# A change to a kernel

A Trainium2 kernel in raw Bass. Each change is traced through the code before it is run; then its result is given, and at the end why.

## The inputs

From the reference program:

~~~python
D_MODEL = 1024
BATCH = 1
SEQ = 512
DEPTH = 1
DEC_BATCH = 1
DEC_SEQ = 64
PAST_LEN = 512
CHUNK = 64
MIX_WIDTH = D_MODEL
R_WIDTH = MIX_WIDTH // 2
R_HEAD = 64
R_HEADS = R_WIDTH // R_HEAD
DECAY_LORA = 64
AAA_LORA = 64
GATE_LORA = 128
R_PROJ = 3 * R_WIDTH + DECAY_LORA + AAA_LORA + GATE_LORA
R_GN_EPS = R_HEAD * 1e-5
M_WIDTH = MIX_WIDTH - R_WIDTH
M_HEADDIM = 64
M_HEADS = M_WIDTH // M_HEADDIM
M_GROUPS = 2
M_STATE = 64
CONV_W = 4
CONV_DIM = M_WIDTH + 2 * M_GROUPS * M_STATE
M_PROJ = M_WIDTH + CONV_DIM + M_HEADS
IN_PROJ = R_PROJ + M_PROJ
N_KEYS = 128
N_EXPERTS = N_KEYS * N_KEYS
P_HEADS = 8
P_QDIM = 256
P_TOPK = 16
PEER_BLOCK = 256
NORM_EPS = 1e-6
kernel_name = 'hymba_rwkv7_mamba2_peer_stream_step'
~~~

The reference program's inputs, by name, type and shape:

~~~text
x_prompt: float32 [1, 512, 1024]
x_sample: float32 [1, 64, 1024]
state_rwkv_shift: float32 [1, 1, 1792]
state_rwkv_wkv: float32 [1, 1, 8, 64, 64]
state_mamba_conv: float32 [1, 1, 3, 768]
state_mamba_ssm: float32 [1, 1, 8, 64, 64]
norm1_w: float32 [1, 1024]
w_in: float32 [1, 1024, 3080]
rwkv_mu: float32 [1, 1792]
rwkv_w0: float32 [1, 512]
rwkv_w2: float32 [1, 64, 512]
rwkv_a0: float32 [1, 512]
rwkv_a2: float32 [1, 64, 512]
rwkv_g2: float32 [1, 128, 512]
rwkv_k_k: float32 [1, 512]
rwkv_k_a: float32 [1, 512]
rwkv_r_k: float32 [1, 8, 64]
rwkv_ln_w: float32 [1, 512]
rwkv_ln_b: float32 [1, 512]
mamba_conv_w: float32 [1, 4, 768]
mamba_conv_b: float32 [1, 768]
mamba_dt_bias: float32 [1, 8]
mamba_A_log: float32 [1, 8]
mamba_D: float32 [1, 8]
mamba_norm_w: float32 [1, 512]
w_out: float32 [1, 1024, 1024]
norm2_w: float32 [1, 1024]
peer_w_q: float32 [1, 1024, 2048]
peer_sub_keys: float32 [1, 2, 128, 128]
peer_u: float32 [1, 16384, 1024]
peer_v: float32 [1, 16384, 1024]
final_norm_w: float32 [1024]
~~~

## The kernel

This version passes the check below. Parts that the changes do not touch are left out, as marked.

~~~python
from contextlib import ExitStack
import numpy as np
import concourse.bass as bass
from concourse import mybir
F32 = mybir.dt.float32
F32R = mybir.dt.float32r
U32 = mybir.dt.uint32
ALU = mybir.AluOpType
ACT = mybir.ActivationFunctionType
AX_X = mybir.AxisListType.X
P = 128
D_MODEL = 1024
# ... lines 13 to 17 left out
R_WIDTH = 512
M_WIDTH = 512
HEADS = 8
HD = 64
# ... lines 22 to 82 left out
def bc(ap, axis, shape):
    return ap.unsqueeze(axis).broadcast_to(shape)
# ... lines 85 to 89 left out
    def __init__(self, core, ctx, name, x=None):
# ... lines 91 to 105 left out
    def sem(self, name):
        return self.ctx.enter_context(self.nc.semaphore(name))
# ... lines 108 to 111 left out
        self.sem, self.n = sem, 0
# ... lines 113 to 119 left out
class Gemm:
    def __init__(self, core, ctx, name, acts, count, dram, banks=(0, 1, 2, 3)):
        self.acts = acts
        self.core, self.count, self.dram, self.banks = core, count, dram, banks
# ... lines 124 to 135 left out
    def split_high(self, act, c):
# ... lines 137 to 139 left out
        act.activation(self.wh[:, c % 2, :], self.raw[:, c % 3, :], ACT.Copy).then_inc(self.high, 1)
# ... lines 141 to 144 left out
    def multiply(self, pe, c, ready=None):
# ... lines 146 to 151 left out
        for half, dt in order:
            if ready is not None and half == 0:
                pe.wait_ge(ready[0], ready[1] + dt + 1)
            cols, w = slice(half * HALF, (half + 1) * HALF), slice(dt * P, (dt + 1) * P)
# ... lines 156 to 160 left out
class Norm:
    def __init__(self, core, ctx, name, acts, which, halves, bank, sq=None):
        self.acts = acts
        self.core, self.which, self.halves, self.b = core, which, halves, bank
# ... lines 165 to 172 left out
        core, ctx, name = self.core, self.ctx, self.name
# ... lines 174 to 195 left out
    def act_high(self, act):
        for dt in range(DT):
            act.wait_ge(self.scaled, self.b9 + dt + 2)
            act.activation(self.acts.hi[:, dt, :], self.y[:, dt % 2, :], ACT.Copy).then_inc(self.high, 1)
    def dve(self, dve):
        dve.wait_ge(self.summed, self.b8 + DT)
        for half in range(2):
            cols = slice(half * HALF, (half + 1) * HALF)
# ... lines 204 to 231 left out
def project_in(core, following):
    nc, a = core.nc, core.a
    with ExitStack() as ctx:
# ... lines 235 to 263 left out
        with nc.Block() as block:
# ... lines 265 to 313 left out
            def _(act):
# ... lines 315 to 330 left out
                for c in range(NCT):
                    act.wait_ge(gemm.done, c + 1)
                    a0, a1 = gemm.out(c, 0), gemm.out(c, 1)
                    n1 = SEQ - HALF
                    if c < RT:
# ... lines 336 to 338 left out
                        act.activation(row[:, SEQ + 1:SEQ + 2], shift_in[:, c:c + 1], ACT.Copy)
                        act.activation(row[:, 1:1 + HALF], a0, ACT.Copy)
                        act.activation(row[:, 1 + HALF:1 + SEQ], a1[:, 0:n1], ACT.Copy)
                        act.activation(row[:, SEQ + 2:], a1[:, n1:], ACT.Copy).then_inc(gemm.taken, 1)
                    elif c < RT + XT_:
# ... lines 344 to 348 left out
                        act.activation(row[:, g + SEQ:g + SEQ + g], cst[:, x, :], ACT.Copy)
                        act.activation(row[:, g:g + HALF], a0, ACT.Copy)
                        act.activation(row[:, g + HALF:g + SEQ], a1[:, 0:n1], ACT.Copy)
                        act.activation(row[:, g + SEQ + g:], a1[:, n1:], ACT.Copy).then_inc(gemm.taken, 1)
                        if x >= 1:
                            silu(x - 1)
                    elif c < RT + XT_ + ZT:
# ... lines 356 to 359 left out
                        act.activation(out[:, c % 3, HALF:TOK], a1, ACT.Silu).then_inc(gemm.taken, 1)
                    else:
                        act.activation(dts[:, 0, 0:HALF], a0[0:8, :], ACT.Identity, bias=dtp[:, 0:1]).then_inc(dtc, 1)
                        act.activation(dts[:, 0, HALF:], a1[0:8, :], ACT.Identity, bias=dtp[:, 0:1]).then_inc(gemm.taken, 1)
                        act.wait_ge(gemm.taken, NCT)
                        link(act.activation(dts[:, 1, :], dts[:, 0, :], ACT.Abs))
                        link(act.activation(dts[:, 2, :], dts[:, 1, :], ACT.Exp, scale=-1.0))
# ... lines 367 to 370 left out
            def _(dve):
# ... lines 372 to 386 left out
                for x in range(XT_):
                    c = RT + x
                    dve.wait_ge(gemm.taken, c + 1)
                    row = px[:, x % 2, :]
                    dve.tensor_copy(conv_out[:, x, 0, :], row[:, SEQ:SEQ + CONV_W - 1]).then_inc(tails, 1)
                    link(dve.tensor_scalar(tmp[:, 0, :], row[:, 0:XWIN], cw[:, x, 0:1], None, ALU.mult))
                    if x >= 1:
                        dve.wait_ge(silued, x)
                    link(dve.scalar_tensor_tensor(out=tmp[:, 1, :], in0=row[:, 1:1 + XWIN], scalar=cw[:, x, 1:2],
                                                  in1=tmp[:, 0, :], op0=ALU.mult, op1=ALU.add))
                    link(dve.scalar_tensor_tensor(out=tmp[:, 0, :], in0=row[:, 2:2 + XWIN], scalar=cw[:, x, 2:3],
                                                  in1=tmp[:, 1, :], op0=ALU.mult, op1=ALU.add))
                    dve.scalar_tensor_tensor(out=tmp[:, 1, :], in0=row[:, 3:3 + XWIN], scalar=cw[:, x, 3:4],
                                             in1=tmp[:, 0, :], op0=ALU.mult, op1=ALU.add).then_inc(conved, 1)
                    dve.wait_ge(conved, x + 1)
                    dve.tensor_copy(conv_out[:, x, 1, :], row[:, XWIN:XWIN + CONV_W - 1]).then_inc(mixed, 1)
                dve.wait_ge(mixed, RT + XT_)
                dve.wait_ge(dtc, 2)
                link(dve.tensor_scalar(dts[:, 0, :], dts[:, 0, :], 0.0, None, ALU.max))
# ... lines 406 to 416 stand in the diff
                j = i + {"A": 1, "Y": 0, "S": 0, "C": -1}[name[0]]
                if 0 <= j < NT:
                    parts.append((name, j))
        parts.append(("B5", i))
    return parts + [(f"C{n}", NT - 1) for n in range(1, 5)]
def last_level(i):
    return LEVELS if TILES[i][1] == P else LEVELS - 1
def mixer_jobs():
    jobs = []
    for part, i in tile_parts():
        one = {
            "A1": [("k", "act"), ("w", "dve"), ("a", "dve"), ("r", "act"), ("v", "act"), ("g", "act"),
                   ("mb", "act"), ("mx", "act"), ("mz", "act")],
            "A2": [("cinc", "act"), ("cexc", "act"), ("dec", "act"), ("cs", "dve"), ("cb0", "dve"), ("cb1", "dve")],
            "A4": [("cst0", "dve"), ("cst1", "dve")],
            "B1": [("bT", "act"), ("kT", "act"), ("aT", "act"), ("rT", "act")]
                  + [(f"{name}{e}", "dve") for name in ("ab", "m") for e in range(2)]
                  + [(f"al{e}", "act") for e in range(2) if TILES[i][1] == P],
            "S1": [("ak0", "dve"), ("ak1", "dve")],
            "S2": [("rb0", "dve"), ("rb1", "dve")],
            "S3": [("rk0", "act"), ("rk1", "act")],
            "B5": [("y", "act"), ("om", "act"), ("u", "act"), ("o", "act"), ("s", "dve")],
            "C4": [("or", "act")],
        }.get(part, [])
        if part[0] == "L":
# ... lines 442 to 444 left out
            one += {1: [("yo0", "dve"), ("yo1", "dve")], 2: [("yd", "dve")], 3: [("st", "dve")]}.get(n, [])
        jobs += [(name, i, taker) for name, taker in one]
    return jobs
class Banks:
    def __init__(self, core, jobs):
        self.core = core
        self.done = core.sem("banks_done")
        self.taken = {"act": core.sem("banks_taken_act"), "dve": core.sem("banks_taken_dve")}
        self.number, self.order, count = {}, [], {"act": 0, "dve": 0}
        for n, (name, i, taker) in enumerate(jobs):
            count[taker] += 1
            self.number[name, i] = n
            self.order.append((self.taken[taker], count[taker]))
# ... lines 458 to 470 left out
    def wait_taken(self, eng, name, i):
        eng.wait_ge(*self.order[self.number[name, i]])
def mix(core, params, om):
    nc, a = core.nc, core.a
    with ExitStack() as ctx:
# ... lines 476 to 480 left out
        wa = sb("wa_sigmoid", P, 2, R_WIDTH)
        einc, eneg, eexc = (sb(n, P, HEADS, HD) for n in ("e_inc", "e_neg", "e_exc"))
        dec2 = sb("decay_cols", P, 2, 4, 2)
        kk, km = sb("kk", P, HEADS, HD), sb("k_mod", P, HEADS, HD)
        bh2, kh2 = (sb(n, P, 2, R_WIDTH) for n in ("b_hat", "k_hat"))
        ah, rh = (sb(n, P, R_WIDTH) for n in ("a_hat", "r_hat"))
        bT, kT, aT, rT = (sb(n, P, 4, P) for n in ("b_hatT", "k_hatT", "a_hatT", "r_hatT"))
# ... lines 488 to 492 left out
        s0d = sb("s_mid_pairs", P, 4, 2, HD)
        st = sb("wkv_states", P, 5, 4, HD)
        us = sb("u_sol", P, HEADS, HD)
        os_ = sb("o_tok", P, HEADS, HD)
        t0, t1, t4 = (sb(n, P, HEADS, HD) for n in ("tmp_a", "bonus_prod", "bonus_v"))
        ys = t0
# ... lines 499 to 510 left out
        ym, t2 = sb("y_mamba", P, HEADS, HD), sb("tmp_c", P, HEADS, HD)
        t5 = sb("state_tmp", P, 4, HD)
        msmall = sb("msmall", P, 4, HEADS)
        pm_in, xbc_in = sb("pm_in", P, 2, RT, P), sb("xbc_in", P, 2, XT_, P)
        z_in, dt_in = sb("z_in", P, 2, ZT, P), sb("dt_in", 8, 2, 2, P)
        b = Banks(core, mixer_jobs())
        rows_in = [core.sem(f"tile_rows_in{n}") for n in range(2)]
        inner = core.sem("inner_acts")
        par_in = params.loaded
        zeroed = core.sem("states_zeroed")
        tanhs = core.sem("wa_sigmoids")
        states = core.sem("states_ready")
        hats = core.sem("hats")
        mt_rdy = core.sem("mT_ready")
        x_rdy, xt_rdy = core.sem("inv_first"), core.sem("invT_first")
        s0d_rdy = core.sem("s_mid_pairs_ready")
        exps = core.sem("exps_ready")
        dab_rdy = core.sem("dA_rows_ready")
        seg_exp = core.sem("segments_exp")
        l_rdy = core.sem("weights_ready")
        cse = core.sem("cs_exps")
# ... lines 532 to 537 stand in the diff
        bonus_sum = core.sem("bonus_summed")
        ksq = core.sem("key_squared")
        skip = core.sem("skip_ready")
        ysq = core.sem("mamba_squared")
        om_rdy, or_rdy = core.sem("mamba_out_ready"), core.sem("rwkv_out_ready")
        bonus, bonus_v = core.sem("bonus_products"), core.sem("bonus_times_v")
        yinv, ginv = core.sem("mamba_inverse_root"), core.sem("group_inverse_root")
        stored = core.sem("states_stored")
        into = [1, 0, 1, 2, 4]
        frm = [0, 1, 0, 1, 3]
        def b_over(eng, i):
            b.wait_taken(eng, "s", i)
            b.wait_taken(eng, "om", i)
            eng.wait_ge(states, i + 1)
            eng.wait_ge(bonus_v, i + 1)
        def a_over(eng, i):
            eng.wait_ge(hats, 4 * (i + 1))
            eng.wait_ge(l_rdy, 2 * (i + 1))
            eng.wait_ge(xdt_rdy, 2 * (i + 1))
            eng.wait_ge(bonus_sum, i + 1)
# ... lines 558 to 564 left out
        def b_fence(eng, i):
            if i:
                b_over(eng, i - 1)
        def run_parts(parts):
            for part, i in tile_parts():
                if part in parts:
                    parts[part](i, *TILES[i])
        def scale_outputs(eng, link, i, T):
# ... lines 573 to 576 left out
            link(eng.tensor_tensor(o, o, bc(small_b[0:T, 6, :], 2, [T, HEADS, HD]), ALU.mult))
# ... lines 578 to 581 left out
        with nc.Block() as block:
            @block.sync
            def _(sp):
# ... lines 585 to 592 left out
                sp.dma_start(st[:, 3, :, :], a["wkv_in"]).then_inc(par_in, 16)
# ... lines 594 to 599 left out
                sp.dma_start(a["wkv_out"][:, 0], st[:, 2, :, :]).then_inc(stored, 16)
                sp.dma_start(a["ssm_out"][:, 0], ht[:, 2, :, :]).then_inc(stored, 16)
                sp.dma_start(a["wkv_out"][:, 1], st[:, 4, :, :]).then_inc(stored, 16)
# ... lines 603 to 605 left out
            def _(pe):
# ... lines 607 to 622 left out
                def a1(i, tok, T, rc, xc):
# ... lines 624 to 641 left out
                def a2(i, tok, T, rc, xc):
# ... lines 643 to 645 left out
                    for name, m in (("cinc", C_DINC), ("cexc", C_DEXC)):
                        o = b.start(pe, name, i)
                        b.finish(pe.matmul(o[0:T, :], cst[0:T, m:m + T], wa[0:T, 0, :], start=True, stop=True))
                    o = b.start(pe, "dec", i)
                    for n in range(4):
                        ins = pe.matmul(o[:, 2 * n:2 * n + 2], wa[0:T, 0, n * P:(n + 1) * P],
# ... lines 652 to 659 left out
                    for g in range(2):
                        o = b.start(pe, f"cb{g}", i)
                        gs = slice(g * HD, (g + 1) * HD)
                        b.finish(pe.matmul(o[0:T, 0:T], xbi[gs, 4], xbi[gs, 5], start=True, stop=True))
                def a4(i, tok, T, rc, xc):
# ... lines 665 to 667 left out
                def scores(name, i, T, lhs, rhs):
                    o = [b.start(pe, f"{name}{e}", i) for e in range(2)]
                    for q in range(4):
                        for e in range(2):
                            es = slice(e * HD, (e + 1) * HD)
                            ins = pe.matmul(o[e][0:T, q * T:(q + 1) * T], lhs[es, q, 0:T], rhs[es, q, 0:T],
                                            start=True, stop=True)
                            if q == 3:
                                b.finish(ins)
                def blocks(name, i, T, lhs, rhs):
                    o = [b.start(pe, f"{name}{e}", i) for e in range(2)]
                    for q in range(4):
                        for e in range(2):
                            es = slice(e * HD, (e + 1) * HD)
                            for d in range(T // HALF_T):
                                ds = slice(d * HALF_T, (d + 1) * HALF_T)
                                ins = pe.matmul(o[e][ds, q * HALF_T:(q + 1) * HALF_T], lhs[es, q, ds], rhs[es, q, ds],
                                                start=True, stop=True)
                            if q == 3:
                                b.finish(ins)
                def by_block(o, T, lhs, rhs, at=0):
                    for q in range(4):
                        for d in range(T // HALF_T):
                            ds = slice(d * HALF_T, (d + 1) * HALF_T)
                            ins = pe.matmul(o[ds, at + q * HALF_T:at + (q + 1) * HALF_T], lhs[ds, q, :], rhs[ds, q, :],
# ... lines 693 to 699 stand in the diff
                        for q in range(4):
                            ins = pe.transpose(o[:, q * T:(q + 1) * T], src[0:T, q * P:(q + 1) * P], ident[0:T, 0:T])
                        b.finish(ins)
                    b.wait_taken(pe, "aT", i)
                    blocks("ab", i, T, bT, aT)
                    blocks("m", i, T, aT, bT)
                    if T == P:
                        lo, hi = slice(0, HALF_T), slice(HALF_T, P)
                        o = [b.start(pe, f"al{e}", i) for e in range(2)]
                        for q in range(4):
                            for e in range(2):
                                es = slice(e * HD, (e + 1) * HD)
                                ins = pe.matmul(o[e][lo, q * HALF_T:(q + 1) * HALF_T], bT[es, q, lo], aT[es, q, hi],
                                                start=True, stop=True)
                                if q == 3:
                                    b.finish(ins)
                def s1(i, tok, T, rc, xc):
                    scores("ak", i, T, kT, aT)
                def s2(i, tok, T, rc, xc):
                    b.wait_taken(pe, "rT", i)
                    scores("rb", i, T, bT, rT)
                def s3(i, tok, T, rc, xc):
                    scores("rk", i, T, kT, rT)
                def level(n):
                    def run(i, tok, T, rc, xc):
                        xbi = xbc_in[:, i % 2, :, 0:T]
                        for e in range(2):
                            if n == 1:
                                pe.wait_ge(x_rdy, 2 * i + e + 1)
                                pe.wait_ge(xt_rdy, 2 * i + e + 1)
                            else:
                                b.wait_taken(pe, f"x{n - 1}{e}", i)
                            b.finish(by_block(b.start(pe, f"q{n}{e}", i), T, mT[:, e], inv[:, e, 0]))
                        for e in range(2):
                            b.wait_taken(pe, f"q{n}{e}", i)
                            o = b.start(pe, f"x{n}{e}", i)
                            by_block(o, T, inv[:, e, 1], pq[:, e])
                            b.finish(by_block(o, T, pq[:, e], inv[:, e, 1], 4 * HALF_T))
                        if n == 1:
                            if i not in (0, 4):
                                b.wait_taken(pe, "st", i - 1)
                            for g in range(2):
                                gs = slice(g * HD, (g + 1) * HD)
                                o = b.start(pe, f"yo{g}", i)
                                b.finish(pe.matmul(o[0:T, 0:4 * HD], xbi[gs, 5], ht[gs, frm[i], :, :],
# ... lines 745 to 753 left out
                        if n == 3:
                            o = b.start(pe, "st", i)
                            for g in range(2):
                                gs = slice(g * HD, (g + 1) * HD)
# ... lines 758 to 761 left out
                def join(i, tok, T, rc, xc):
                    lo, hi = slice(0, HALF_T), slice(HALF_T, P)
# ... lines 764 to 775 left out
                def b5(i, tok, T, rc, xc):
                    vt, bh, kh = vt2[:, i % 2], bh2[:, i % 2], kh2[:, i % 2]
                    last = last_level(i)
                    pe.wait_ge(s0d_rdy, 2 * (i + 1))
                    cols = [slice(h * HD, (h + 1) * HD) for h in range(HEADS)]
                    def pair_state(o, lhs, q, first):
                        pe.matmul(o[0:T, q * P:(q + 1) * P], lhs[:, q, 0:T],
                                  s0d[:, q].rearrange("p e d -> p (e d)"), start=first, stop=False,
# ... lines 784 to 803 left out
                    outs("om", i, T, ym)
# ... lines 805 to 807 left out
                    for q in range(4):
                        pair_state(o, rT, q, q == 0)
# ... lines 810 to 835 left out
                run_parts({"A1": a1, "A2": a2, "A4": a4, "B1": b1, "S1": s1, "S2": s2, "S3": s3, "B5": b5, "C4": c4,
                           **{f"L{n}": level(n) for n in range(1, LEVELS)}, f"L{LEVELS}": join})
            @block.scalar
            def _(act):
                act.wait_ge(par_in, 7 * 16)
                def take(name, i, dst, cols, func=ACT.Copy, **kw):
# ... lines 842 to 845 left out
                def a1(i, tok, T, rc, xc):
# ... lines 847 to 853 left out
                    for n in range(2):
                        b.wait_taken(act, ("w", "a")[n], i)
                        act.activation(wa[0:T, n, :], wa[0:T, n, :], ACT.Sigmoid).then_inc(tanhs, 1)
                    take("r", i, rt[0:T], 512)
                    take("v", i, vt[0:T], 512)
                    take("g", i, gt[0:T], 512)
                    take("mb", i, mbt[0:T, :], P + 16)
                    take("mx", i, mxt[0:T], 512)
                    take("mz", i, mzt[0:T], 512)
                def a2(i, tok, T, rc, xc):
                    o = b.get(act, "cinc", i)
                    o3 = o[0:T, :].rearrange("p (h d) -> p h d", d=HD)
                    act.activation(eneg[0:T], o3, ACT.Exp, scale=-1.0).then_inc(exps, 1)
                    b.took(act.activation(einc[0:T], o3, ACT.Exp), "cinc", i)
                    take("cexc", i, eexc[0:T], 512, ACT.Exp)
                    take("dec", i, dec2[:, i % 2, :, :], 8, ACT.Exp)
                    b.wait_taken(act, "cs", i)
                    act.activation(ecs2[0:T, i % 2], csv[0:T], ACT.Exp).then_inc(cse, 1)
                    act.activation(hdec2[0:HD, i % 2, :], msmall[0:HD, 0, 0:4], ACT.Exp).then_inc(cse, 1)
                    act.activation(hdec2[HD:P, i % 2, :], msmall[HD:P, 0, 4:8], ACT.Exp).then_inc(cse, 1)
                    act.wait_ge(knorm_in, i + 1)
                    act.activation(small[0:T, 1, :], small[0:T, 0, :], ACT.Sqrt).then_inc(knorm, 1)
                def a4(i, tok, T, rc, xc):
                    for g in range(2):
                        b.wait_taken(act, f"cst{g}", i)
# ... lines 879 to 885 stand in the diff
                        if T == P:
                            take(f"al{e}", i, mL[:, e], 4 * HALF_T)
                def s3(i, tok, T, rc, xc):
                    for e in range(2):
                        take(f"rk{e}", i, rk[0:T, e, :, 0:T], 4 * T)
                def last_blocks(name, i, e, T):
                    o = b.get(act, name, i)[:, :].rearrange("p (x q t) -> p x q t", x=2, t=HALF_T)
                    if T == P:
                        act.activation(inv[0:HALF_T, e, 0], o[0:HALF_T, 0], ACT.Copy)
                    for d in range(T // HALF_T):
                        ds = slice(d * HALF_T, (d + 1) * HALF_T)
                        ins = act.activation(xt[ds, e, :, ds], o[ds, 1], ACT.Copy)
                    b.took(ins, name, i)
                def join(i, tok, T, rc, xc):
                    lo, hi = slice(0, HALF_T), slice(HALF_T, P)
                    for name, out, dst in ((f"q{LEVELS}", hi, pq[hi]), (f"x{LEVELS}", lo, xt[lo, :, :, hi])):
                        for e in range(2):
                            o = b.get(act, f"{name}{e}", i)[out, 0:4 * HALF_T].rearrange("p (q t) -> p q t", t=HALF_T)
                            b.took(act.activation(dst[:, e], o, ACT.Copy), f"{name}{e}", i)
                def level(n):
                    def run(i, tok, T, rc, xc):
                        for e in range(2):
                            if n < LEVELS - 1:
                                take(f"x{n}{e}", i, inv[0:T, e].rearrange("p x q t -> p (x q t)"), 8 * HALF_T)
                            else:
                                last_blocks(f"x{n}{e}", i, e, T)
# ... lines 912 to 917 stand in the diff
                        act.wait_ge(hats, 4 * (i + 1) + 2)
                    take("y", i, ys[0:T], 512)
                    take("om", i, om[:, 4:8, tok:tok + T], 4 * T)
                    take("u", i, us[0:T], 512)
                    take("o", i, os_[0:T], 512)
                def c2(i, tok, T, rc, xc):
                    act.wait_ge(gnorm_in, i + 1)
                    act.activation(small_b[0:T, 5, :], small_b[0:T, 4, :], ACT.Sqrt).then_inc(gnorm, 1)
                def c4(i, tok, T, rc, xc):
                    take("or", i, om[:, 0:4, tok:tok + T], 4 * T)
                run_parts({"A1": a1, "A2": a2, "A4": a4, "B1": b1, "S3": s3, "B5": b5, "C2": c2, "C4": c4,
                           **{f"L{n}": level(n) for n in range(1, LEVELS)}, f"L{LEVELS}": join})
            @block.gpsimd
            def _(pool):
                pool.memset(st[:, 0, :, :], 0.0).then_inc(zeroed, 1)
                pool.memset(ht[:, 0, :, :], 0.0).then_inc(zeroed, 1)
                pool.memset(s0d[:], 0.0).then_inc(zeroed, 1)
                pool.memset(xt[:], 0.0).then_inc(zeroed, 1)
                pool.wait_ge(par_in, 7 * 16)
                link = core.chains["pool"].on(pool)
                TT = pool.tensor_tensor
                def row(n, T):
                    return rows[0:T, n, :].rearrange("p (h d) -> p h d", d=HD)
                def per_head(ap, T):
                    return bc(ap, 2, [T, HEADS, HD])
                def a1(i, tok, T, rc, xc):
                    a_fence(pool, i)
                    b.wait_taken(pool, "k", i)
                    link(TT(kk[0:T], kt[0:T], row(2, T), ALU.mult))
                    TT(t0[0:T], kk[0:T], kk[0:T], ALU.mult).then_inc(ksq, 1)
                def a2(i, tok, T, rc, xc):
                    b.wait_taken(pool, "mb", i)
                    pool.tensor_copy(dab[0:T, :, 0:T], bc(mbt2[0:T, i % 2, P + 8:P + 16], 2, [T, HEADS, T])).then_inc(dab_rdy, 1)
                    b.wait_taken(pool, "mx", i)
                    TT(xdt2[0:T, i % 2], mxt2[0:T, i % 2], per_head(mbt2[0:T, i % 2, P:P + 8], T), ALU.mult).then_inc(xdt_rdy, 1)
                def a3(i, tok, T, rc, xc):
                    pool.wait_ge(kmod, i + 1)
                    b.wait_taken(pool, "r", i)
                    link(TT(t1[0:T], rt[0:T], km[0:T], ALU.mult))
                    TT(t1[0:T], t1[0:T], row(4, T), ALU.mult).then_inc(bonus, 1)
                    pool.wait_ge(cse, 3 * (i + 1))
# ... lines 959 to 965 stand in the diff
                        TT(x, x, bc(cst[0:T, C_IDB:C_IDB + HALF_T], 1, [T, 4, HALF_T]), ALU.add).then_inc(x_rdy, 1)
                def s3(i, tok, T, rc, xc):
                    for e in range(2):
                        b.wait_taken(pool, f"rk{e}", i)
                        x = rk[0:T, e, :, 0:T]
                        TT(x, x, bc(cst[0:T, C_TRI:C_TRI + T], 1, [T, 4, T]), ALU.mult).then_inc(rk_rdy, 1)
                def l1(i, tok, T, rc, xc):
                    TT(t2[0:T], mxt2[0:T, i % 2], per_head(heads_row[0:T, :], T), ALU.mult).then_inc(skip, 1)
                def y2(i, tok, T, rc, xc):
                    b.wait_taken(pool, "yd", i)
                    b.wait_taken(pool, "mz", i)
                    pool.wait_ge(skip, i + 1)
                    link(TT(ym[0:T], ym[0:T], t2[0:T], ALU.add))
# ... lines 979 to 987 stand in the diff
                        pool.wait_ge(or_rdy, i)
                    pool.wait_ge(bonus_sum, i + 1)
                    TT(t4[0:T], vt2[0:T, i % 2], per_head(bonus2[0:T, i % 2, :], T), ALU.mult).then_inc(bonus_v, 1)
                def c3(i, tok, T, rc, xc):
                    if i < NT - 1:
                        scale_outputs(pool, link, i, T)
                run_parts({"A1": a1, "A2": a2, "A3": a3, "B1": b1, "S3": s3, "L1": l1, "Y2": y2, "L5": l5, "B5": b5, "C3": c3})
            @block.vector
            def _(dve):
                link = core.chains["dve"].on(dve)
                dve.wait_ge(par_in, 7 * 16)
                dve.wait_ge(zeroed, 4)
                TT, STT, TS = dve.tensor_tensor, dve.scalar_tensor_tensor, dve.tensor_scalar
                def row(n, T):
                    return rows[0:T, n, :].rearrange("p (h d) -> p h d", d=HD)
                def h3(ap):
                    return ap.rearrange("p (h d) -> p h d", d=HD)
                def per_head(ap, T):
                    return bc(ap, 2, [T, HEADS, HD])
                def mask4(c, T):
                    return bc(cst[0:T, c:c + T], 1, [T, 4, T])
                def block_mask(c, T):
                    return bc(cst[0:T, c:c + HALF_T], 1, [T, 4, HALF_T])
                def in_blocks(name, i, T, dst, mask):
                    o = b.get(dve, name, i)[0:T, 0:4 * HALF_T].rearrange("p (q t) -> p q t", t=HALF_T)
                    b.took(TT(dst, o, block_mask(mask, T), ALU.mult), name, i)
                def q4(o, T):
                    return o[0:T, 0:4 * T].rearrange("p (q t) -> p q t", t=T)
                def a1(i, tok, T, rc, xc):
                    a_fence(dve, i)
                    for n, name in enumerate(("w", "a")):
                        o = b.get(dve, name, i)[0:T, :]
                        b.took(TT(wa[0:T, n, :], o, rows[0:T, n, :], ALU.add), name, i)
                def a2(i, tok, T, rc, xc):
                    dve.wait_ge(ksq, i + 1)
                    dve.tensor_reduce(small[0:T, 0, :], t0[0:T], AX_X, ALU.add).then_inc(knorm_in, 1)
                    dve.wait_ge(tanhs, 2 * (i + 1))
                    dve.wait_ge(knorm_in, i + 1)
                    b.wait_taken(dve, "k", i)
                    link(STT(out=t0[0:T], in0=h3(wa[0:T, 1, :]), scalar=1.0, in1=row(3, T), op0=ALU.subtract, op1=ALU.mult))
                    STT(out=km[0:T], in0=t0[0:T], scalar=1.0, in1=kt[0:T], op0=ALU.add, op1=ALU.mult).then_inc(kmod, 1)
                    dve.wait_ge(kmod, i + 1)
                def a2b(i, tok, T, rc, xc):
                    o = b.get(dve, "cs", i)
                    dve.tensor_copy(csv[0:T], o[0:T, 0:16].rearrange("p (a h) -> p a h", h=HEADS))
                    b.took(dve.tensor_copy(msmall[:, 0, :], o[:, 16:24]), "cs", i)
                    for g in range(2):
                        o = b.get(dve, f"cb{g}", i)
                        b.took(TT(cb[0:T, g, 0:T], o[0:T, 0:T], cst[0:T, C_TRI:C_TRI + T], ALU.mult), f"cb{g}", i)
                def a3(i, tok, T, rc, xc):
                    dve.wait_ge(knorm, i + 1)
# ... lines 1039 to 1045 stand in the diff
                def a4(i, tok, T, rc, xc):
                    b.wait_taken(dve, "cs", i)
                    for g in range(2):
                        o = b.get(dve, f"cst{g}", i)
                        for h in range(4):
                            ins = TS(seg2[0:T, i % 2, 4 * g + h, 0:T], o[0:T, h * T:(h + 1) * T],
                                     csv[0:T, 0, 4 * g + h:4 * g + h + 1], 0.0, ALU.subtract, ALU.min)
                        b.took(ins, f"cst{g}", i)
                    dve.wait_ge(bonus, i + 1)
                    dve.tensor_reduce(bonus2[0:T, i % 2, :], t1[0:T], AX_X, ALU.add).then_inc(bonus_sum, 1)
                def a5(i, tok, T, rc, xc):
                    b.wait_taken(dve, "dec", i)
                    b.wait_taken(dve, "r", i)
                    if i:
                        b.wait_taken(dve, "rT", i - 1)
                    STT(out=h3(ah[0:T, :]), in0=kk[0:T], scalar=-1.0, in1=eexc[0:T], op0=ALU.mult, op1=ALU.mult).then_inc(hats, 1)
                    TT(h3(rh[0:T, :]), rt[0:T], einc[0:T], ALU.mult).then_inc(hats, 1)
                    for g in range(2):
                        dve.wait_ge(seg_exp, 2 * i + g + 1)
                        b.wait_taken(dve, f"cb{g}", i)
                        sg = seg2[0:T, i % 2, 4 * g:4 * g + 4, 0:T]
                        TT(sg, sg, bc(cb[0:T, g, 0:T], 1, [T, 4, T]), ALU.mult).then_inc(l_rdy, 1)
# ... lines 1068 to 1077 stand in the diff
                    b.wait_taken(dve, "ab1", i)
# ... lines 1079 to 1084 stand in the diff
                        b.took(TT(dst[0:T, e, :, 0:T], o, mask4(mask, T), ALU.mult), f"{name}{e}", i)
                def s1(i, tok, T, rc, xc):
                    masked("ak", i, T, ak, C_MS)
                def s2(i, tok, T, rc, xc):
                    masked("rb", i, T, rb, C_TRI)
                def level(n):
                    def run(i, tok, T, rc, xc):
                        for e in range(2):
                            in_blocks(f"q{n}{e}", i, T, pq[0:T, e], C_LEV + n * HALF_T)
                        if n == 4:
                            dve.wait_ge(ysq, i + 1)
                            link(dve.tensor_reduce(msmall[0:T, 1, 0:2],
                                                   t2[0:T].rearrange("p (g h) d -> p g (h d)", g=2), AX_X, ALU.add))
                            TS(msmall[0:T, 2, 0:2], msmall[0:T, 1, 0:2], 1.0 / 256, NORM_EPS, ALU.mult,
                               ALU.add).then_inc(mnorm_in, 1)
                        if n == 5:
                            dve.wait_ge(mnorm, i + 1)
                            dve.reciprocal(msmall[0:T, 1, 0:2], msmall[0:T, 3, 0:2]).then_inc(yinv, 1)
                    return run
                def y1(i, tok, T, rc, xc):
                    for g in range(2):
                        o = b.get(dve, f"yo{g}", i)[0:T, 0:4 * HD]
                        b.took(TT(ym[0:T, 4 * g:4 * g + 4, :], h3(o),
                                  bc(ecs2[0:T, i % 2, 0, 4 * g:4 * g + 4], 2, [T, 4, HD]), ALU.mult), f"yo{g}", i)
                def y2(i, tok, T, rc, xc):
                    o = b.get(dve, "yd", i)[0:T, :]
                    b.wait_taken(dve, "yo1", i)
                    b.took(TT(ym[0:T], h3(o), ym[0:T], ALU.add), "yd", i)
                def y3(i, tok, T, rc, xc):
                    link(TT(t5[:], ht[:, frm[i]], bc(hdec2[:, i % 2, :], 2, [P, 4, HD]), ALU.mult))
                    o = b.get(dve, "st", i)[:, 0:4 * HD]
                    b.took(TT(ht[:, into[i]], h3(o), t5[:], ALU.add), "st", i)
                    b.wait_taken(dve, "st", i)
                def b5(i, tok, T, rc, xc):
                    o = b.get(dve, "s", i)[:, 0:4 * HD]
                    dve.wait_ge(s0d_rdy, 2 * (i + 1))
                    for e in range(2):
                        es = slice(e * HD, (e + 1) * HD)
                        ins = TT(t5[es], h3(o[es]), s0d[es, :, e, :], ALU.add)
                    b.took(ins, "s", i)
                    b.wait_taken(dve, "s", i)
                    TT(st[:, into[i]], t5[:], bc(dec2[:, i % 2, :, 1], 2, [P, 4, HD]), ALU.mult).then_inc(states, 1)
                def c1(i, tok, T, rc, xc):
                    b.wait_taken(dve, "o", i)
                    if i:
                        dve.wait_ge(or_rdy, i)
                    link(dve.tensor_reduce(small_b[0:T, 0, :], os_[0:T], AX_X, ALU.add))
                    link(TS(small_b[0:T, 1, :], small_b[0:T, 0, :], 1.0 / HD, None, ALU.mult))
                    link(TT(os_[0:T], os_[0:T], per_head(small_b[0:T, 1, :], T), ALU.subtract))
                    link(TT(t1[0:T], os_[0:T], os_[0:T], ALU.mult))
                    link(dve.tensor_reduce(small_b[0:T, 2, :], t1[0:T], AX_X, ALU.add))
                    TS(small_b[0:T, 4, :], small_b[0:T, 2, :], 1.0 / HD, GN_EPS, ALU.mult, ALU.add).then_inc(gnorm_in, 1)
                def c3(i, tok, T, rc, xc):
                    dve.wait_ge(gnorm, i + 1)
# ... lines 1139 to 1145 stand in the diff
    with ExitStack() as ctx:
        gemm = Gemm(core, ctx, "wout", acts, DT, a["w_out"])
        om = acts.x
        x_in = [core.sem(f"res_in{n}") for n in range(4)]
        high, low, added = core.sem("o_high"), core.sem("o_low"), core.sem("res_added")
        with nc.Block() as block:
            @block.sync
            def _(sp):
                gemm.load(sp, 0)
                gemm.load(sp, 1)
                gemm.load(sp, 2)
                for n in range(4):
                    sp.wait_ge(low, 2 * n + 2)
                    sp.dma_start(acts.x[:, 2 * n:2 * n + 2, :], a["x"][:, 2 * n:2 * n + 2]).then_inc(x_in[n], 16)
                for c in range(3, DT):
                    gemm.load(sp, c)
                for c in range(3):
                    following.load(sp, c)
            @block.gpsimd
# ... lines 1165 to 1175 left out
            def _(act):
                for dt in range(DT):
                    if dt == 2:
                        gemm.split_high(act, 0)
                    act.activation(acts.hi[:, dt, :], om[:, dt, :], ACT.Copy).then_inc(high, 1)
# ... lines 1181 to 1199 left out
def route_jobs(nq):
    jobs, h = [], 0
    for c in range(nq):
        for _ in range(4 if c == 4 else 2 if c > 4 else 0):
            jobs.append(("hidden", h))
            h += 1
        jobs.append(("q", c))
    return jobs + [("hidden", n) for n in range(h, AHEAD4)]
def route(core, norm, gemm, jobs, sel, numbers):
    nc, a = core.nc, core.a
    with ExitStack() as ctx:
# ... lines 1211 to 1242 left out
        with nc.Block() as block:
# ... lines 1244 to 1263 left out
            def _(pool):
                pool.memset(sc[:, :, NT - 1, :], 0.0).then_inc(zeroed, 1)
                def match_keys(h, side):
                    pool.wait_ge(matched, 2 * h + side + 1)
                    e4 = match[:, side].rearrange("p n (a b) -> p n a b", a=TOPK)
                    pool.tensor_tensor(e4, e4, bc(idf[:, h % 2, side], 2, [P, NT, TOPK, TOPK]), ALU.mult).then_inc(keyed, 1)
# ... lines 1270 to 1298 left out
            def _(act):
                def take_scores(c):
# ... lines 1301 to 1305 left out
                    act.activation(sc[:, c % 2, 0:4, :], bank.rearrange("p (n k) -> p n k", n=4), ACT.Copy)
                    bank = core.bank(5 + 2 * (c % 2))
                    act.activation(sc[0:DEC_SEQ, c % 2, 4, :], bank[0:DEC_SEQ, 0:P], ACT.Copy).then_inc(s_taken, 1)
# ... lines 1309 to 1313 left out
                for j, (kind, n) in enumerate(jobs):
# ... lines 1315 to 1317 left out
                    if kind == "q":
                        if n >= 2:
                            act.wait_ge(s_done, n - 1)
                        act.activation(qT[:, n % 2, 0:HALF], gemm.out(j, 0), ACT.Copy)
                        act.activation(qT[:, n % 2, HALF:], gemm.out(j, 1), ACT.Copy).then_inc(gemm.taken, 1)
# ... lines 1323 to 1331 left out
                for n, (tok, T, _, _) in enumerate(TILES):
                    act.wait_ge(turned, n + 1)
                    act.activation(sel[:, :, tok:tok + T],
                                   core.psum[:, 4 + n % 2, 0:3 * P].rearrange("p (k t) -> p k t", k=3)[:, :, 0:T],
                                   ACT.Copy).then_inc(sel_out, 1)
            @block.vector
            def _(dve):
# ... lines 1339 to 1357 left out
                def finish_picks(h):
                    hs = slice(h * TOPK, (h + 1) * TOPK)
# ... lines 1360 to 1371 left out
                for h in range(P_HEADS):
# ... lines 1373 to 1381 left out
                    link(dve.tensor_tensor(c4, bc(val[:, 0], 3, grid), bc(val[:, 1], 2, grid), ALU.add))
# ... lines 1383 to 1387 left out
                    for side in range(2):
                        dve.tensor_tensor(match[:, side].rearrange("p n (a b) -> p n a b", a=TOPK), bc(rkf[:, side], 3, grid),
# ... lines 1390 to 1396 left out
class U:
# ... lines 1398 to 1407 left out
    def split_high(self, act, g, jj):
        act.wait_ge(self.loaded[jj // 2], g * 16 + 16)
        act.activation(self.hi[:, jj % 2], self.raw[:, jj // 2, jj % 2], ACT.Copy).then_inc(self.high, 1)
# ... lines 1411 to 1414 left out
def spread_gates(core, acts, u, sel, iota):
    nc, a = core.nc, core.a
    with ExitStack() as ctx:
# ... lines 1418 to 1445 left out
        with nc.Block() as block:
# ... lines 1447 to 1488 left out
            def _(pe):
                pe.sem_inc(hid_done, 4)
                with pe.Fori(0, steps) as it:
                    for g in range(PER):
# ... lines 1493 to 1499 left out
                        if g in AFTER:
# ... lines 1501 to 1503 left out
                            cols = slice(half * HALF, (half + 1) * HALF)
                            for dt in range(DT):
                                w = slice(dt * P, (dt + 1) * P)
# ... lines 1507 to 1510 left out
            def _(act):
                def gate(it, g):
                    act.wait_ge(onehots, it * PER + g + 1)
                    for t in range(ACT_T):
                        o = pair[:, g % SLOTS, FOUR + t, :]
                        ins = act.activation(o, o, ACT.Copy, scale=curg[:, g, t:t + 1])
# ... lines 1517 to 1523 left out
                with act.Fori(0, steps) as it:
                    for g in range(LEAD):
                        gate(it, g)
                    for g in range(PER):
# ... lines 1528 to 1534 left out
                        act.activation(stage[:, b, :, r * FOUR:(r + 1) * FOUR, :], src, ACT.Copy).then_inc(staged, 1)
                        if g in SPLIT:
# ... lines 1537 to 1539 left out
                            act.activation(uh[:, s], u.raw[:, s, 0], ACT.Copy).then_inc(u_high, 1)
# ... lines 1541 to 1551 left out
            def _(dve):
                dve.sem_inc(lasts, 1)
                dve.sem_inc(bank_done, SLOTS)
                with dve.Fori(0, steps) as it:
# ... lines 1556 to 1564 left out
                    for g in range(PER):
                        dve.wait_ge(bank_done, it * PER + g + 1)
                        n = FOUR + ACT_T
                        dve.tensor_tensor(pair[:, g % SLOTS, 0:n, :], bc(iota[:, :], 1, [P, n, N_KEYS]),
                                          bc(cur[:, g].rearrange("p a t -> p (a t)")[:, 0:n], 2, [P, n, N_KEYS]),
# ... lines 1570 to 1572 left out
def experts(core, acts, u, following):
    nc, a = core.nc, core.a
    with ExitStack() as ctx:
# ... lines 1576 to 1597 left out
        def groups(whole, loaded, before=None, after=None, align=None):
# ... lines 1599 to 1642 left out
        def split_v_high(act, g, q):
            act.wait_ge(v_in[q], g * 16 + 16)
            act.wait_ge(out_done, g * OUTS + 4 * q + 4 + OUTS)
            act.activation(vh[:, q], v_raw[:, q], ACT.Copy).then_inc(v_high, 1)
# ... lines 1647 to 1649 left out
        def hidden(pe, g):
            for jj in range(JJ):
# ... lines 1652 to 1654 left out
                for half in range(2):
                    o = core.psum[:, 2 * (jj % 2) + half, 0:HALF]
                    cols = slice(half * HALF, (half + 1) * HALF)
                    for dt in range(DT):
                        w = slice(dt * P, (dt + 1) * P)
# ... lines 1660 to 1662 left out
        def out(pe, g, par):
            for k in range(OUTS):
# ... lines 1665 to 1669 left out
                for jj in range(JJ):
                    if k == 0:
                        pe.wait_ge(w_low, g * JJ + jj + 1 + 2)
                    w = slice(jj * QW + dt % 2 * P, jj * QW + dt % 2 * P + P)
                    cols = slice(half * HALF, (half + 1) * HALF)
# ... lines 1675 to 1683 left out
        def gated_high(act, g, par, jj):
# ... lines 1685 to 1687 left out
            act.activation(wh[:, par, jj, :], prod[:, jj % 2, :], ACT.Copy).then_inc(w_high, 1)
# ... lines 1689 to 1791 left out
        core = Core(nc, ctx, a)
# ... lines 1793 to 1880 left out
~~~

## The check

Each version is built for the chip and then run in the instruction-level simulator with its race detector on. The run must end, and the outputs must be finite and agree with the reference within bounds. A version can fail by a data race, a semaphore race, a deadlock, NaN or inf, wrong values, a read of memory that it has not written, or a refusal by the build. The simulator fills memory that was never written with NaN and refuses most reads of bytes that still belong to an earlier tile.

## Change 1, to the kernel above

~~~diff
--- before.py
+++ after.py
@@ -406,11 +406,11 @@
                 link(dve.tensor_tensor(dto[:, 0, :], dts[:, 0, :], dts[:, 1, :], ALU.add))
                 dve.tensor_scalar(dto[:, 1, :], dto[:, 0, :], dtp[:, 2:3], -1.0, ALU.mult, ALU.mult).then_inc(dtv, 1)
 def tile_parts():
-    parts = [(name, 0) for name in ("A1", "A2", "A2b", "A3", "A4", "A5")]
-    between = {1: ("C1", "Y1", "S1", "A1"), 2: ("C2", "A2", "Y2", "A2b", "S2"), 3: ("C3", "A3", "Y3", "S3"),
-               4: ("A4", "C4"), 5: ("A5",)}
+    parts = [(name, 0) for name in ("A1", "A2", "A2b", "A3", "A4", "A3b", "A5")]
+    between = {1: ("C1", "Y1", "S1", "A1"), 2: ("C2", "A2", "Y2", "A2b", "S2"), 3: ("C3", "A3", "Y3"),
+               4: ("A4", "C4", "A3b"), 5: ("A5",)}
     for i in range(NT):
-        parts.append(("B1", i))
+        parts += [("B1", i), ("S3", i)]
         for n in range(1, last_level(i) + 1):
             parts.append((f"L{n}", i))
             for name in between.get(n, ()):
@@ -532,6 +532,8 @@
         xdt_rdy = core.sem("xdt_ready")
         rk_rdy = core.sem("rkT_ready")
         kmod = core.sem("k_mod_ready")
+        kscaled = core.sem("k_scaled")
+        yscaled = core.sem("mamba_scaled")
         knorm_in, knorm = core.sem("key_norm_arg"), core.sem("key_norm")
         mnorm_in, mnorm = core.sem("mamba_norm_arg"), core.sem("mamba_norm")
         gnorm_in, gnorm = core.sem("group_norm_arg"), core.sem("group_norm")
@@ -693,7 +695,6 @@
                                             start=True, stop=True)
                     return ins
                 def b1(i, tok, T, rc, xc):
-                    b_fence(pe, i)
                     for n, (name, src) in enumerate((("bT", bh2[:, i % 2]), ("kT", kh2[:, i % 2]), ("aT", ah), ("rT", rh))):
                         pe.wait_ge(hats, 4 * i + n + 1)
                         o = b.start(pe, name, i)
@@ -879,7 +880,6 @@
                         sg = seg2[0:T, i % 2, 4 * g:4 * g + 4, 0:T]
                         act.activation(sg, sg, ACT.Exp).then_inc(seg_exp, 1)
                 def b1(i, tok, T, rc, xc):
-                    b_fence(act, i)
                     for name, dst in (("bT", bT), ("kT", kT), ("aT", aT), ("rT", rT)):
                         take(name, i, dst[:, :, 0:T], 4 * T)
                     for e in range(2):
@@ -912,6 +912,11 @@
                         if n == 4:
                             act.wait_ge(mnorm_in, i + 1)
                             act.activation(msmall[0:T, 3, 0:2], msmall[0:T, 2, 0:2], ACT.Sqrt).then_inc(mnorm, 1)
+                        if n == 5:
+                            act.wait_ge(yinv, i + 1)
+                            for g in range(2):
+                                y = ym[0:T, 4 * g:4 * g + 4, :]
+                                act.activation(y, y, ACT.Copy, scale=msmall[0:T, 1, g:g + 1]).then_inc(yscaled, 1)
                     return run
                 def b5(i, tok, T, rc, xc):
                     if i + 1 < NT:
@@ -959,7 +964,6 @@
                     pool.wait_ge(xdt_rdy, 2 * i + 1)
                     TT(xw2[0:T, i % 2], xdt2[0:T, i % 2], per_head(ecs2[0:T, i % 2, 1, :], T), ALU.mult).then_inc(xdt_rdy, 1)
                 def b1(i, tok, T, rc, xc):
-                    b_fence(pool, i)
                     for e in range(2):
                         b.wait_taken(pool, f"m{e}", i)
                         x = inv[0:T, e, 0]
@@ -979,9 +983,7 @@
                     link(TT(ym[0:T], ym[0:T], mzt2[0:T, i % 2], ALU.mult))
                     TT(t2[0:T], ym[0:T], ym[0:T], ALU.mult).then_inc(ysq, 1)
                 def l5(i, tok, T, rc, xc):
-                    pool.wait_ge(yinv, i + 1)
-                    yg = ym[0:T].rearrange("p (g h) d -> p g (h d)", g=2)
-                    link(TT(yg, yg, bc(msmall[0:T, 1, 0:2], 2, [T, 2, 4 * HD]), ALU.mult))
+                    pool.wait_ge(yscaled, 2 * (i + 1))
                     TT(ym[0:T], ym[0:T], row(7, T), ALU.mult).then_inc(om_rdy, 1)
                 def b5(i, tok, T, rc, xc):
                     if i:
@@ -1039,7 +1041,9 @@
                     link(TS(small[0:T, 2, :], small[0:T, 1, :], 1e-12, None, ALU.max))
                     link(dve.reciprocal(small[0:T, 3, :], small[0:T, 2, :]))
                     link(TT(kk[0:T], kk[0:T], per_head(small[0:T, 3, :], T), ALU.mult))
-                    link(TT(t0[0:T], kk[0:T], h3(wa[0:T, 1, :]), ALU.mult))
+                    TT(t0[0:T], kk[0:T], h3(wa[0:T, 1, :]), ALU.mult).then_inc(kscaled, 1)
+                def a3b(i, tok, T, rc, xc):
+                    dve.wait_ge(kscaled, i + 1)
                     b.wait_taken(dve, "cinc", i)
                     TT(h3(bh2[0:T, i % 2, :]), t0[0:T], eneg[0:T], ALU.mult).then_inc(hats, 1)
                     TT(h3(kh2[0:T, i % 2, :]), km[0:T], eneg[0:T], ALU.mult).then_inc(hats, 1)
@@ -1068,10 +1072,6 @@
                 def b1(i, tok, T, rc, xc):
                     b_fence(dve, i)
                     for e in range(2):
-                        es = slice(e * HD, (e + 1) * HD)
-                        TT(s0d[es, :, e, :], st[es, frm[i]], bc(dec2[es, i % 2, :, 0], 2, [HD, 4, HD]),
-                           ALU.mult).then_inc(s0d_rdy, 1)
-                    for e in range(2):
                         in_blocks(f"ab{e}", i, T, mT[0:T, e], C_MSB)
                     for e in range(2):
                         in_blocks(f"m{e}", i, T, inv[0:T, e, 0], C_LEV)
@@ -1079,6 +1079,10 @@
                     for e in range(2):
                         link(TT(mT[0:T, e], mT[0:T, e], block_mask(C_IDB, T), ALU.add))
                         TT(inv[0:T, e, 1], mT[0:T, e], block_mask(C_LTB, T), ALU.mult).then_inc(xt_rdy, 1)
+                    for e in range(2):
+                        es = slice(e * HD, (e + 1) * HD)
+                        TT(s0d[es, :, e, :], st[es, frm[i]], bc(dec2[es, i % 2, :, 0], 2, [HD, 4, HD]),
+                           ALU.mult).then_inc(s0d_rdy, 1)
                 def masked(name, i, T, dst, mask):
                     for e in range(2):
                         o = q4(b.get(dve, f"{name}{e}", i), T)
@@ -1139,7 +1143,7 @@
                     dve.reciprocal(small_b[0:T, 6, :], small_b[0:T, 5, :]).then_inc(ginv, 1)
                     if i == NT - 1:
                         scale_outputs(dve, link, i, T)
-                run_parts({"A1": a1, "A2": a2, "A2b": a2b, "A3": a3, "A4": a4, "A5": a5, "Y1": y1, "Y2": y2, "Y3": y3, "B1": b1, "S1": s1, "S2": s2, "B5": b5, "C1": c1, "C3": c3,
+                run_parts({"A1": a1, "A2": a2, "A2b": a2b, "A3": a3, "A3b": a3b, "A4": a4, "A5": a5, "Y1": y1, "Y2": y2, "Y3": y3, "B1": b1, "S1": s1, "S2": s2, "B5": b5, "C1": c1, "C3": c3,
                            **{f"L{n}": level(n) for n in range(1, LEVELS)}})
 def project_out(core, acts, norm, following):
     nc, a = core.nc, core.a
~~~

### Trace

1. Hunks in order.
- `tile_parts`: S3 moves from level 3 to directly behind B1. A3b is added at level 4 and, for tile 0, behind A4. The job numbers in `Banks` follow.
- New semaphores `kscaled`, `yscaled`.
- `b_fence` is removed from `b1` on PE, ACT and Pool. DVE keeps it.
- ACT level 5 scales `ym` by `msmall[0:T, 1, g]`, with two increments of `yscaled`.
- Pool `l5` waits for `yscaled` and drops its own scaling.
- DVE `a3` is split. `t0` increments `kscaled`, and `a3b` writes `bh2` and `kh2` and increments `hats`.
- DVE `b1` writes `s0d` last. `run_parts` gains A3b.

2. Part table. `name[0]` of "A3b" is "A", so j = i+1, as for A3. Tile 0 has A3, A4, A3b, A5. Tile i+1 has A3 at level 3, A4 then A3b at level 4, and A5 at level 5. No job is listed under A3b, so no bank number is lost. `hats` still rises as bh, kh, ah, rh, so PE's `4 * i + n + 1` keeps its meaning.

3. Is `t0` safe between `a3` and `a3b`? `dve.wait_ge(kscaled, i + 1)` orders the read behind the write. `ys = t0` is written by ACT in B5 of tile i, after `act.wait_ge(hats, 4 * (i + 1) + 2)`, which needs both `hats` increments of `a3b` for tile i+1. For i = 0 that is 6: four from tile 0 and two from tile 1. A3b at level 4 precedes B5 on DVE, so this closes without a cycle. A4 does not need `hats` in its printed DVE, ACT or Pool lines; the PE lines of A4 are left out. `km` is rewritten only in DVE's later `a2`, behind the `hats` wait of DVE's `a_fence`, which covers the `kh2` read.

4. Is ACT's update of `ym` ordered? Pool's y2 links the `ym` product, then reads `ym` for `t2` and increments `ysq`. DVE level 4 waits `ysq`, then increments `mnorm_in`; ACT makes the root and increments `mnorm`; DVE level 5 inverts it and increments `yinv`; ACT waits `yinv, i + 1`. The two activations touch disjoint heads 0-3 and 4-7, and `yscaled` reaches 2(i+1), which Pool awaits: 2 for tile 0, 6 for tile 2, 10 for tile 4. A per-partition pointer scale on an activation is legal by the Trainium skill's ScalarE page.

5. Could `msmall` row 1 be overwritten while ACT reads it? The next writer is DVE level 4 of i+1, behind `ysq`, whose Pool producer sits behind `l5` of tile i with its `yscaled` wait. `t2` closes likewise: Pool's next `l1` comes after `l5`, which follows the DVE reduction through `yinv`. On ACT level 5, `yinv` depends on DVE after q5, which ACT does not hold up there. No cycle.

6. `s0d` last in DVE `b1`: its old readers are PE `b5(i-1)` and DVE `b5(i-1)`, and DVE's kept `b_fence` waits for "s" and "om" taken. PE and DVE `b5` both wait for `s0d_rdy` at `2 * (i + 1)`. Closed.

7. ACT without the fence. `bT`, `kT`, `aT`, `rT` of tile i are written after PE's transposes finish. The Trainium skill's TensorE page states that matmuls complete in program order, so `b5(i-1)` has finished reading by then. The same holds for `mL` and `rk`. Pool's mask on the old `rk` precedes PE's use of it through `rk_rdy`; that wait is in unprinted lines. Pool `b1` touches `inv` only behind `m{e}` taken, which DVE gives after its own fence.

8. PE's inputs in the moved S3. Its body is only `scores("rk", i, T, kT, rT)`. The preceding B1 waits `b.wait_taken(pe, "aT", i)`. ACT takes bT, kT, aT, rT in that order, so this covers `kT` and `aT` but not `rT`. The wait `b.wait_taken(pe, "rT", i)` stands in `s2`, which now comes at level 2, after S3. Before the change S2 preceded S3 and covered it. Question: does anything else order ACT's write of `rT` before these matmuls?

9. The only other wait is inside `b.start`, whose lines are left out. PSUM has 8 banks. If jobs rotate over all 8, job n waits for the taker of job n-8. A full tile (T = 128) numbers its jobs from B1 as bT 0, kT 1, aT 2, rT 3, ab 4-5, m 6-7, al 8-9, rk 10-11. `scores` starts both banks first; rk1 (11) then waits for job 3, which is rT. So tiles 0 to 3 are covered by the bank reuse.

10. Tile 4 has T = 64, and `if T == P` omits al. The numbers become rk0 = 8 and rk1 = 9. Their banks wait for jobs 0 and 1, bT and kT. PE already waited for aT, job 2. Nothing waits for job 3. PE's matmul `lhs[es, q, 0:T], rhs[es, q, 0:T]` with rhs `rT` is then unordered with ACT's `take("rT", ...)` into `rT[:, :, 0:T]`. PE's transposes are its own work and do not show that ACT copied them out. DVE takers of ab and m are not awaited before rk, and they do not wait for `rT` of tile 4.

11. Would timing hide it? Between aT taken and the rk matmuls stand 16 small matmuls of `blocks("ab")` and `blocks("m")`, so ACT has probably finished and values would be right. That is timing, not order; a race detector reports an unordered pair. The rotation depth is the uncertainty: with 6 banks rk1 would wait for job 3 and the read would be covered.

12. Banks and progress. PE S3 needs only ACT takes that precede its own in ACT's order. Pool's `s3` follows Pool's `b1`, which depends on DVE `m`. PE level 1 waits for `x_rdy` after S3 is issued. No cycle appears.

13. Weighing. The scaling on ACT, the A3b split, the moved `s0d` and the removed fences all close. The open one is `rT`: S3 lost the S2 wait in front of it, and at the 64-token tile the eight-bank rotation does not replace it. The forecast is a data race in SBUF between ACT's copy into `rT` and PE's rk matmuls of tile 4, subject to the unprinted rotation.

Verdict before the run: it fails with a data race (chance of passing: 27 in 100).

### Result

The version failed with a data race.

~~~text
RaceCondition: Single-core race (core 0)
READ(r_hatT) without proper synchronization with prior op WRITE(r_hatT) which is Activation instruction #389, but this READ is only synchronized with Activation instructions through #388.
Prior Instruction I-5298 : ACT Activation wait:S[banks_done]>=288 out=[dt.float32@r_hatT_set:[[512, 128], [128, 4], [1, 64]]] in=[dt.float32@banks_set+3584:[[4096, 128], [1, 256]], 0, 1, 0] func=ActivationFunctionType.Copy  update:S[banks_taken_act]++1
Current Instruction I-4511 :  PE Matmult wait:S[banks_taken_act]>=159 out=[dt.float32@banks_set+2048:[[4096, 64], [1, 64]]] in=[dt.float32@r_hatT_set:[[512, 64], [1, 64]], dt.float32@k_hatT_set:[[512, 64], [1, 64]]] start_tensor_calc=True stop_tensor_calc=True tile_size=(64, 64) tile_position=(0, 0) 
  Fi
~~~

## Trying a fix

Step 10 found this fault: the message's write of `r_hatT`, Activation #389, is the `rT` take, while the 64-wide matmul is ordered only through #388. S3 needs its own wait for the `rT` take; no other printed `scores` or `blocks` call lacks its operand's wait. The message is cut after "Fi".

~~~diff
--- before.py
+++ after.py
@@ -721,4 +721,5 @@
                     scores("rb", i, T, bT, rT)
                 def s3(i, tok, T, rc, xc):
+                    b.wait_taken(pe, "rT", i)
                     scores("rk", i, T, kT, rT)
                 def level(n):
~~~

The new wait places every rk matmul behind ACT's copy into `rT`, in all five tiles. ACT takes `rT` in B1, ahead of anything that needs rk, so no cycle arises and no count changes. The remaining risk is a race the first one hid, from the three removed fences. DVE's kept fence reaches PE through `xt_rdy` and ACT through the level 1 takes, which covers the double-buffered tiles. A pass is likely. Chance of passing: 89 in 100.

The patched version passed the check.

The run confirms that PE's own wait for the `rT` take is enough for the check, with A3b, the ACT scaling and the removed fences kept; it was not run on a chip. The patch cures the fault and gives up no part of the change: the one wait that it adds is for data that the rk matmuls read. The wait left in `s2` follows it in PE's queue and adds no order. No run tested the fence removals alone.

## Why change 1 failed

The deciding rule, from the message and the Trainium skill's overview, is that engines are independent and need a semaphore between them. In the kernel before the change, S2 ran before S3 in PE's queue, so its wait for the `rT` take protected both readers. A chip could multiply with stale or partly written `rT` (not run); nothing but timing prevents it.

The trace in hindsight. Steps 8 to 10 decided it, and they hold. Recounted, step 11's 16 matmuls are 8 for ab plus 8 for m. Step 9 guessed the rotation depth because the body of `b.start` is left out. The message's `banks_done` >= 288 makes rT job 287, and offsets 3584 and 2048 put rT in bank 7 and rk0 in bank 4, which fits eight rotating banks. Step 11's remark on timing stays not run.

To carry over. When a part is moved earlier in one engine's program, list the waits it inherited from the parts it jumps over, and test bank-reuse cover separately on the short tile, where skipped jobs shift the rotation.
